# A change to a kernel

A Trainium2 kernel in Tile. Each change is traced through the code before it is run; then its result is given, and at the end why.

## The inputs

From the reference program:

~~~python
D_MODEL = 1024
BATCH = 1
SEQ = 256
DEPTH = 2
FOX_HEADS = 8
FOX_HEAD_DIM = 64
FOX_WIDTH = FOX_HEADS * FOX_HEAD_DIM
MLA_HEADS = 8
MLA_NOPE_DIM = 64
MLA_ROPE_DIM = 32
MLA_V_DIM = 64
MLA_WIDTH = MLA_HEADS * MLA_V_DIM
D_MIX = FOX_WIDTH + MLA_WIDTH
Q_LORA_RANK = 256
KV_LORA_RANK = 128
ROPE_THETA = 10000.0
IN_WIDTH = 3 * FOX_WIDTH + FOX_HEADS + Q_LORA_RANK + KV_LORA_RANK + MLA_ROPE_DIM
Q_BLOCK = 128
N_GROUPS = 8
EXPERTS_PER_GROUP = 4
N_EXPERTS = N_GROUPS * EXPERTS_PER_GROUP
TOP_K_IN_GROUP = 2
D_EXPERT = 256
EXPERT_BLOCK = 128
NORM_EPS = 1e-6
MIX_WIDTH = D_MODEL // 2
RET_HEAD_DIM = 128
RET_HEADS = MIX_WIDTH // RET_HEAD_DIM
RET_CHUNK = 128
ROPE_BASE = 10000.0
RWKV_HEAD_DIM = 64
RWKV_HEADS = MIX_WIDTH // RWKV_HEAD_DIM
DECAY_LORA = 64
AAA_LORA = 64
GATE_LORA = 128
CONV_WIDTH = 3
N_BRANCHES = 3
RET_COLS = 4 * MIX_WIDTH
RWKV_COLS = 3 * MIX_WIDTH + DECAY_LORA + AAA_LORA + GATE_LORA
CONV_COLS = 3 * MIX_WIDTH
N_GROUPS_2 = 4
TOP_K = 2
def setup_inputs(seed=0):
    out = dict(first_inputs(seed))
    for name, value in second_inputs(seed + 1).items():
        if name != "x":
            out[name + "_2"] = value
    return out
def setup_inputs(seed=0):
    import zlib
    import numpy as np
    out = dict(_drawn_inputs(seed))
    spreads = {}
    factors = {'q_norm': 2.889,
     'norm1_g_2': 3.206,
     'norm2_g_2': 3.994,
     'final_norm_g_2': 8.601,
     'b_ada_2': 2.672,
     'b_gate_2': 8.0,
     'ret_gn_g_2': 8.0,
     'rwkv_k_k_2': 17.804,
     'rwkv_gn_g_2': 29.979,
     'b_router_group_2': 22.755,
     'b_router_expert_2': 7.081}
    for name, (base, spread) in spreads.items():
        noise = np.random.default_rng([zlib.crc32(name.encode()), seed]).standard_normal(out[name].shape)
        drawn = base * np.exp(spread * noise) if base else spread * noise
        out[name] = __import__('jax').numpy.asarray(drawn.astype(out[name].dtype))
    for name, factor in factors.items():
        out[name] = (out[name] * factor).astype(out[name].dtype)
    return out
~~~

## The kernel

This version passes the check below. Parts that the changes do not touch are left out, as marked.

~~~python
import math
from contextlib import ExitStack, contextmanager, nullcontext
import numpy as np
import concourse.bass as bass
import concourse.tile as tile
from concourse import mybir
from concourse.bass import ds
F32 = mybir.dt.float32
BF = mybir.dt.bfloat16
F32R = mybir.dt.float32r
I32 = mybir.dt.int32
AF = mybir.ActivationFunctionType
OP = mybir.AluOpType
# ... lines 14 to 34 left out
P2, NP2 = _cols([("norm1", 8), ("norm2", 8), ("mu", 14)])
M2, NM2 = _cols([("b_gate", 24), ("ret_gn", 4), ("w0", 4),
                 ("a0", 4), ("k_k", 4), ("k_a", 4), ("r_k", 4), ("gn", 4), ("conv", 12), ("router", 8 * 36),
# ... lines 38 to 40 left out
C2, NC2 = _cols([("msn", 128), ("msk", 128), ("msl", 64), ("b1t", 64), ("b1l", 64), ("eye", 64), ("lev", 320),
                 ("sel2", 2), ("blk1", 128)])
# ... lines 43 to 56 left out
def consts2():
# ... lines 58 to 61 left out
    return fill(C2, NC2, dict(msn=np.concatenate([r < c, -1.0 * (r <= c)], 1), msk=np.concatenate([r < c, r <= c], 1),
                              msl=c < r, b1t=(r % 2 == 0) & (c == r + 1), b1l=(r % 2 == 1) & (c == r - 1), eye=r == c,
                              lev=np.concatenate(lev, 1), sel2=blk[:, ::64], blk1=blk))
# ... lines 65 to 99 left out
    def tile(self, shape, dt=F32, name=None):
        n, size = int(np.prod(shape[1:])), 2 if dt == BF else 1
        v = self.block[:shape[0], self.used:self.used + -(-n // size)]
        self.used += -(-n // size)
        if dt == BF:
            v = v.bitcast(BF)[:, :n]
        names = "abc"[:len(shape) - 1]
        return v.rearrange(f"p ({' '.join(names)}) -> p {' '.join(names)}", **dict(zip(names, shape[1:])))
class Stream:
# ... lines 109 to 111 left out
        self.pools, self.live, self.held = {}, {}, []
# ... lines 113 to 117 left out
    def pump(self):
        while self.next < len(self.seq):
            rings, parts = self.seq[self.next]
            ring = next((r for r in rings if r in self.pools and self.live[r] < self.pools[r][1]), None)
            if ring is None:
                return
            t = self.pools[ring][0].tile([128, 4096], F32, tag="w" + ring, name="w" + ring)
            for dst, src in parts:
                with self.tc.issue_after(self.last.ins) if self.last is not None else nullcontext():
                    self.last = self.engine.dma_start(dst(t), src)
# ... lines 128 to 135 left out
    def done(self, n=1):
        for _ in range(n):
# ... lines 138 to 140 left out
class Kernel:
# ... lines 142 to 146 left out
        self.offset = {}
# ... lines 148 to 179 left out
    def split(self, pool, src, shape, tags=("wh", "wl"), pool_every=0):
# ... lines 181 to 184 left out
        with self.after_norm():
            nc.scalar.copy(hv, src)
# ... lines 187 to 192 left out
        mm = self.nc.tensor.matmul
        mm(p, lhsT=lhs[0], rhs=rhs[0], start=first, stop=False)
        mm(p, lhsT=lhs[0], rhs=rhs[1], start=False, stop=False)
        self.last_mm = mm(p, lhsT=lhs[1], rhs=rhs[0], start=False, stop=last)
    def warm(self, p, n):
        rhs = self.ident_bf[:, None, :].to_broadcast([128, p.shape[1] // 128, 128])
        for _ in range(n):
# ... lines 200 to 214 left out
    def tok_units(self, pool, psum, w, n, x):
        ps = [psum.tile([128, n], F32, name="ptok", tag="mm") for _ in range(2)]
        for kk in range(4):
            ws = self.split(pool, w[:, 2 * kk:2 * kk + 2, :n], (2, 512)) if n == 512 else self.split_n(pool, w, kk, n)
            for j in range(2):
                k = 2 * kk + j
# ... lines 221 to 223 left out
            if kk < 3:
                yield
        return ps
    def split_n(self, pool, w, kk, n):
        nc = self.nc
        hi = pool.tile([128, 2, 512], F32R, name="wh", tag="wh", bufs=self.wbufs)
        lo = pool.tile([128, 2, 512], F32R, name="wl", tag="wl", bufs=self.wbufs)
        src = w[:, 2 * kk:2 * kk + 2, :n]
        with self.after_norm():
            nc.scalar.copy(hi[:, :, :n], src)
            nc.vector.tensor_tensor(lo[:, :, :n], src, hi[:, :, :n].bitcast(F32), op=OP.subtract)
        return hi, lo
    def split_slot(self, flat, src):
        nc = self.nc
        hi, lo = (flat(n, F32R).rearrange("p (c s) -> p c s", c=4) for n in ("xh", "xl"))
        nc.scalar.copy(hi, src)
        nc.vector.tensor_tensor(lo, src, hi.bitcast(F32), op=OP.subtract)
        return [(hi[:, c], lo[:, c]) for c in range(4)]
    def out_proj(self, pool, psum, work, mg, gate_row, part, tag="t5", bufs=4):
        for c in range(2):
            w = self.st.get().rearrange("p (k c) -> p k c", k=8)
            units = self.tok_units(pool, psum, w, 512, mg)
            for kk in range(3):
                next(units)
                if c and kk == 1:
# ... lines 249 to 275 left out
    def route_start(self, sb, psum, tag, wr, npart, bufs=1):
        self.rt = dict(wr=wr, n=wr.shape[2], ss=sb.tile([128, npart, 2], F32, name="rss"), part=0, npart=npart,
                       lt=psum.tile([128, 2, wr.shape[2]], F32, name="lt", tag=tag, bufs=bufs))
    def route_part(self, psum, tag, bufs, xT, junk, k0, nk):
# ... lines 280 to 284 left out
        for kk in range(0, nk, 2):
            p = psum.tile([128, 2, 2, 128], F32, name="pT", tag=tag, bufs=bufs)
            for i in range(2):
                for t in range(2):
                    k = k0 + kk + i
                    nc.tensor.transpose(p[:, i, t], self.H[:, t, 128 * k:128 * k + 128], self.ident)
            dst = xT[:, 256 * kk:256 * kk + 512]
            if kk % 4 == 0:
                nc.vector.tensor_copy(dst, p.rearrange("p i t s -> p (i t s)"))
            else:
                nc.scalar.copy(dst, p.rearrange("p i t s -> p (i t s)"))
            for i in range(2):
                for t in range(2):
                    k, o = k0 + kk + i, 256 * (kk + i) + 128 * t
                    self.last_lt = nc.tensor.matmul(rt["lt"][:, t], lhsT=xT[:, o:o + 128], rhs=rt["wr"][:, k], start=k == 0 and t == 0,
                                     stop=k == 7, skip_group_check=True)
    def route_end(self, sb, row):
        nc, rt = self.nc, self.rt
        ss = sb.tile([128, 2], F32, name="rms2")
        nc.vector.tensor_reduce(ss, rt["ss"].rearrange("p n t -> p t n"), axis=AX.X, op=OP.add)
        nc.vector.tensor_scalar(ss, ss, 1.0 / D, EPS, op0=OP.mult, op1=OP.add)
        self.rsqrt(sb, self.rstd, ss, 2)
        L = self.logits[:, :, :rt["n"]]
        nc.vector.tensor_tensor(L, rt["lt"], self.rstd[:, :, None].to_broadcast([128, 2, rt["n"]]), op=OP.mult)
        if row is not None:
            nc.vector.tensor_tensor(L, L, row[:, None, :].to_broadcast([128, 2, rt["n"]]), op=OP.add)
    def normed(self, sb, work, psum, flat, hold, gain, shift=None):
        nc = self.nc
        scaled = [flat("scaled"), flat("scaled")]
        r = self.row_rstd(sb, scaled)
        for c in range(2):
            cc = slice(512 * c, 512 * c + 512)
            nc.scalar.activation(scaled[0][:, cc], self.H[:, 0, cc], AF.Copy, scale=r[:, 0:1])
            self.norm_diag = nc.vector.tensor_scalar(scaled[1][:, cc], self.H[:, 1, cc], r[:, 1:2], None, op0=OP.mult)
        hs = hold.tile([128, 4, 4, 256], F32R, name="hT", tag="w" + self.hold)
        self.warm(psum[0].tile([128, 512], F32, name="pwarm", tag="mm"), 10)
        hi, lo = (hs[:, 0], hs[:, 2]), (hs[:, 1], hs[:, 3])
        out = []
        for kk in range(4):
            p = psum[kk % len(psum)].tile([128, 2, 2, 128], F32, name="pT", tag="mm")
            for i in range(2):
                for t in range(2):
                    k = 2 * kk + i
                    nc.tensor.transpose(p[:, i, t], scaled[t][:, 128 * k:128 * k + 128], self.ident)
            for i in range(2):
                k = 2 * kk + i
                h, l = hi[k // 4][:, k % 4], lo[k // 4][:, k % 4]
                src, g = p[:, i].rearrange("p t s -> p (t s)"), gain[:, k:k + 1]
                if shift is None:
                    self.norm_act = nc.scalar.activation(h, src, AF.Copy, scale=g)
                    self.norm_dve = nc.vector.scalar_tensor_tensor(l, src, g, h.bitcast(F32), op0=OP.mult, op1=OP.subtract)
# ... lines 336 to 342 stand in the diff
                        nc.vector.tensor_scalar(f, src, g, b, op0=OP.mult, op1=OP.add)
                    nc.vector.tensor_tensor(l, f, h.bitcast(F32), op=OP.subtract)
                out.append((h, l))
        return out
    def hold_slots(self, rings, n):
        for _ in range(n):
            self.st.add(rings, [])
    def add_moe_loads(self, blk, l, rings):
        gu, dn = self.a[f"gu{blk}_{l}"], self.a[f"dn{blk}_{l}"]
        whole = lambda t: t
        if blk == 1:
            for p in range(NE // 2):
                if p == MID[blk]:
                    self.hold_slots(rings, 2)
                if p == NE // 2 - 1:
                    rings = rings.replace("b", "")
                for ab in range(2):
                    w = 1024 if p == NE // 2 - 1 and ab else 4096
                    self.st.add(rings, [(lambda t, o=o, w=w: t[:, o:o + w], gu[2 * p + ab, :, o:o + w])
                                        for o in range(0, 4096, w)])
                cut = 2 if p == NE // 2 - 1 else 1
                self.st.add(rings, [(lambda t, o=o, w=w: t[:, o:o + w], dn[e, :, i * w:(i + 1) * w])
                                    for w in [2048 // cut] for a, e in enumerate((2 * p, 2 * p + 1)) for i in range(cut)
                                    for o in [2048 * a + i * w]])
        else:
            for e in range(NE):
                if e == MID[blk]:
                    self.hold_slots(rings, 3)
                if e == NE - 1:
                    rings = rings.replace("b", "")
                for i in range(2):
                    w = 1024 if e == NE - 1 and i else 4096
                    self.st.add(rings, [(lambda t, o=o, w=w: t[:, o:o + w], gu[e, i, :, o:o + w])
# ... lines 376 to 384 left out
        self.offset[name] = o
# ... lines 386 to 392 left out
    def rotary_tables(self, work, blk, name, n, out):
# ... lines 394 to 399 left out
        ang = work.tile([128, 2, n], F32, name="ang", tag="t5", bufs=3)
        for t in range(2):
            nc.vector.tensor_scalar(ang[:, t], inv[:, o:o + n], pf[:, t:t + 1], None, op0=OP.mult)
        k = work.tile([128, 2, n], F32, name="turns", tag="t5", bufs=3)
# ... lines 404 to 415 left out
    def rotate(self, pool, dst, x1, x2, cos, sin, shape, tag, bufs):
# ... lines 417 to 421 left out
        for d, u, v, op in ((dst[0], x1, x2, OP.subtract), (dst[1], x2, x1, OP.add)):
# ... lines 423 to 426 left out
    def add_mixer2_loads(self, l, rings):
        self.add_tiles(f"wm2_{l}", [n for _, _, n in mixer2_tiles()], rings)
# ... lines 429 to 436 left out
    def ada(self, sc, z, bias, mod, work, psum):
# ... lines 438 to 447 left out
        part = work.tile([128, 512], F32, name="adapart", tag="t5", bufs=3)
        nc.scalar.copy(part, pa)
# ... lines 450 to 454 left out
    def row_of(self, psum, dst, col, tag="mm"):
        nc = self.nc
        for c in range(2):
# ... lines 458 to 462 left out
            nc.scalar.copy(dst[:, 512 * c:512 * c + 512], p.rearrange("p a b -> p (a b)"))
    def mixer2(self, l, prm, mod, cs, nslot, hold, spare, spare_ring, late_ring, gs2, row):
        nc, tc = self.nc, self.tc
        norm1, mu = (prm[:, P2[n][0]:sum(P2[n])] for n in ("norm1", "mu"))
        cos, sin = cs
        with ExitStack() as ctx:
            slots = ctx.enter_context(tc.tile_pool(name="m2s", bufs=1, reuse_waits="tile"))
            early = ExitStack()
            eslots = early.enter_context(tc.tile_pool(name="m2e", bufs=nslot["s"], reuse_waits="tile", side="right"))
            sb = ctx.enter_context(tc.tile_pool(name="m2", bufs=1, reuse_waits="tile"))
            work = ctx.enter_context(tc.tile_pool(name="m2w", bufs=2, reuse_waits="tile"))
            psum = ctx.enter_context(tc.tile_pool(name="m2p", bufs=4, space=PSUM, reuse_waits="tile"))
            flat = lambda name, dt=F32, tag="s": (eslots if tag == "s" else slots).tile([128, 1024], dt, name=name, tag=tag,
                                                                                        bufs=nslot[tag])
            dflat = lambda name, dt=F32: flat(name, dt, "d")
            feat = lambda name, tag="s": flat(name, F32, tag).rearrange("p (c s) -> p c s", c=4)
            tokm = lambda name, tag="s": flat(name, F32, tag).rearrange("p (t d) -> p t d", t=2)
            t5 = lambda shape, name: work.tile(shape, F32, name=name, tag="t5", bufs=3)
            ch = lambda shape, name: psum.tile(shape, F32, name=name, tag="ch", bufs=2)
            par = sb.tile([128, NM2], F32, name="par")
            nc.scalar.dma_start(par, self.a["mix2"][l])
            pv = lambda name: par[:, M2[name][0]:M2[name][0] + M2[name][1]]
            xa, xb = (spare.tile([128, 4096], F32, name=n, tag="w" + spare_ring) for n in ("xa", "xb"))
            carve = Carve(xa).tile
            xslot = lambda i: xb[:, 1024 * i:1024 * i + 1024]
            xfeat = lambda i: xslot(i).rearrange("p (c s) -> p c s", c=4)
            cst = carve([128, NC2])
            nc.scalar.dma_start(cst, self.a["c2"])
            cv = lambda name: cst[:, C2[name][0]:C2[name][0] + C2[name][1]]
            smask = carve([128, 256])
            nc.gpsimd.memset(smask, 1.0)
            nc.gpsimd.memset(smask.rearrange("p (c s) -> p c s", s=64)[:, :, 0:1], 0.0)
            mu1 = sb.tile([128, 14], F32, name="mu1")
            nc.vector.tensor_scalar(mu1, mu, -1.0, 1.0, op0=OP.mult, op1=OP.add)
            gs = sb.tile([128, 8], F32, name="gs")
            nc.vector.scalar_tensor_tensor(gs, mod[:, 8:16], 1.0, norm1, op0=OP.add, op1=OP.mult)
            hT = self.normed(sb, work, [psum], flat, hold, gs, mod[:, 0:8])
            def next_w(n=512, k=8):
# ... lines 501 to 513 stand in the diff
                nc.vector.tensor_reduce(m, xv, axis=AX.X, op=OP.add)
                nc.vector.tensor_scalar(m, m, 1.0 / hd, None, op0=OP.mult)
                nc.vector.tensor_tensor(xv, xv, m[:, :, :, None].to_broadcast([128, 2, nh, hd]), op=OP.subtract)
                sq = tokm("hsq", tag)
                nc.scalar.activation(sq, x, AF.Square)
                va = work.tile([128, 2, nh], F32, name="hv", tag=f"hv{nh}")
                nc.vector.tensor_reduce(va, sq.rearrange("p t (h d) -> p t h d", h=nh), axis=AX.X, op=OP.add)
                nc.vector.tensor_scalar(va, va, 1.0 / hd, eps, op0=OP.mult, op1=OP.add)
                r = work.tile([128, 2, nh], F32, name="hr", tag=f"hr{nh}")
                self.rsqrt(work, r.rearrange("p t h -> p (t h)"), va.rearrange("p t h -> p (t h)"), 2 * nh)
                nc.vector.tensor_tensor(xv, xv, r[:, :, :, None].to_broadcast([128, 2, nh, hd]), op=OP.mult)
            mg = [feat("mg", "d"), feat("mg", "d")]
            def gates(br):
                gt = [feat("gt", "d"), feat("gt", "d")]
                for hc in range(2):
                    w = next_w()
                    for c in range(4):
                        b = pv("b_gate")[:, 8 * br + 4 * hc + c:8 * br + 4 * hc + c + 1]
                        nc.scalar.activation(gt[hc][:, c], fproj(w, c), AF.Sigmoid, bias=b)
                        if c == 3:
                            self.st.done()
                        yield
                return gt
            def branch(br, y, gt, first):
                ys = self.split_slot(dflat, y)
                w = next_w(1024, 4)
                for o2 in range(4):
                    ws = self.split(work, w[:, :, 256 * o2:256 * o2 + 256], (4, 256))
                    for i in range(2):
                        p = psum.tile([128, 256], F32, name="pbr", tag="mm")
                        for k in range(4):
                            self.mm3(p, [x[:, k, 128 * i:128 * i + 128] for x in ws], ys[k], k == 0, k == 3)
                        oc = 2 * o2 + i
                        g, m = gt[oc // 4][:, oc % 4], mg[oc // 4][:, oc % 4]
                        if first:
                            nc.vector.tensor_tensor(m, g, p, op=OP.mult)
                        else:
                            nc.vector.tensor_tensor(g, g, p, op=OP.mult)
                            nc.gpsimd.tensor_tensor(m, m, g, op=OP.add)
                    if o2 == 3:
                        self.st.done()
                    yield
            def dense():
                cv_ = feat("cv", "d")
                w = next_w()
                for c in range(4):
                    nc.scalar.copy(cv_[:, c], fproj(w, c))
                    yield
                self.st.done()
                w = next_w()
                for c in range(4):
                    nc.vector.tensor_tensor(cv_[:, c], cv_[:, c], fproj(w, c), op=OP.mult)
                    yield
                self.st.done()
                cvw = pv("conv").rearrange("p (i c) -> p i c", i=3)
                yc = feat("yc", "d")
# ... lines 570 to 576 stand in the diff
                    nc.vector.tensor_tensor(yc[:, c], yc[:, c], fproj(w, c), op=OP.mult)
                    yield
                self.st.done()
                gt = yield from gates(2)
                yield from branch(2, yc, gt, True)
                decay = feat("decay")
                nc.scalar.dma_start(decay, self.a["decay"].rearrange("p (h i) -> p h i", h=4))
                bc = lambda x, t: x[:, t:t + 1, :].to_broadcast([128, 4, 64])
                def rotated(name, ps):
                    dst = tokm(name)
                    for t, p in enumerate(ps):
                        p = p.rearrange("p (h d) -> p h d", h=4)
                        d = dst[:, t].rearrange("p (h d) -> p h d", h=4)
                        self.rotate(work, (d[:, :, :64], d[:, :, 64:]), p[:, :, :64], p[:, :, 64:], bc(cos, t), bc(sin, t),
                                    [4, 64], "t5", 3)
                    self.st.done()
                    return dst
                def flipped(name, src):
                    tr = feat(name)
                    for h in range(4):
                        p = ch([128, 256], "prt")
                        for t in range(2):
                            nc.tensor.transpose(p[:, 128 * t:128 * t + 128], src[:, t, 128 * h:128 * h + 128], self.ident)
                        nc.scalar.copy(tr[:, h], p)
                    return tr
                rq = rotated("rq", (yield from tproj(next_w())))
                yield
                rk = rotated("rk", (yield from tproj(next_w())))
                yield
                qT = flipped("rqT", rq)
                rv, rg = tokm("rv"), tokm("rg")
                for t, p in enumerate((yield from tproj(next_w()))):
                    nc.scalar.copy(rv[:, t], p)
# ... lines 610 to 619 left out
                def scores(h):
# ... lines 621 to 623 left out
                    sc = t5([128, 384], "rsc")
# ... lines 625 to 628 left out
                for h in range(4):
# ... lines 630 to 638 left out
                    nc.scalar.copy(ro[:, :, 128 * h:128 * h + 128], p)
# ... lines 640 to 643 left out
                yr = feat("yr", "t")
                for c in range(4):
# ... lines 646 to 648 left out
                    nc.vector.tensor_scalar(yr[:, c], p, pv("ret_gn")[:, c:c + 1], None, op0=OP.mult)
# ... lines 650 to 657 left out
            def fill(n):
                for _ in range(n):
# ... lines 660 to 662 left out
            wa = carve([128, 256])
# ... lines 664 to 668 left out
            nc.scalar.activation(wa[:64], wa[:64], AF.Tanh)
            def project(name, m0, tag="s"):
                dst = feat(name, tag)
                w = next_w()
                for c in range(4):
                    shifted(dst[:, c], w, c, m0 + c)
                self.st.done()
                return dst
            k_ = project("k", 4)
            wal = pv("wa_lora")
            lw, a_ = xfeat(2), feat("a")
            for c in range(4):
                cc = slice(128 * c, 128 * c + 128)
                p = ch([128, 256], "plw")
                nc.tensor.matmul(p, lhsT=wal[:64, cc], rhs=wa[:64], start=True, stop=True)
                nc.scalar.activation(lw[:, c], p, AF.Sigmoid, bias=pv("w0")[:, c:c + 1])
                p = ch([128, 256], "pla")
                nc.tensor.matmul(p, lhsT=wal[64:, cc], rhs=wa[64:], start=True, stop=True)
                nc.scalar.activation(a_[:, c], p, AF.Sigmoid, bias=pv("a0")[:, c:c + 1])
            wr = pv("router").rearrange("p (k c) -> p k c", k=8)
            with tc.issue_after(self.last_mm.ins):
                pw = ch([128, 36], "pshift")
                for k in range(8):
                    nc.tensor.matmul(pw, lhsT=mod[:, 24 + k:25 + k].to_broadcast([128, 128]), rhs=wr[:, k], start=k == 0,
                                     stop=k == 7)
                nc.vector.tensor_tensor(row, row, pw, op=OP.add)
                nc.vector.tensor_tensor(wr, wr, gs2[:, :, None].to_broadcast([128, 8, 36]), op=OP.mult)
            rate = -math.exp(-0.5)
            cum = feat("cum")
            for c in range(4):
                nc.vector.tensor_tensor_scan(cum[:, c], smask, lw[:, c], 0.0, op0=OP.mult, op1=OP.add)
            nc.vector.tensor_tensor(lw, cum, lw, op=OP.subtract)
# ... lines 701 to 707 stand in the diff
                for c in range(4):
                    nc.tensor.matmul(pn[:, t, 2 * c:2 * c + 2], lhsT=sq[:, c, 128 * t:128 * t + 128], rhs=cv("sel2"),
                                     start=True, stop=True)
            kn = carve([128, 2, 8])
            nc.vector.tensor_scalar(kn, pn, 1e-12, None, op0=OP.max)
            kr = carve([128, 2, 8])
            self.rsqrt(sb, kr.rearrange("p t h -> p (t h)"), kn.rearrange("p t h -> p (t h)"), 16)
            for c in range(4):
                nc.vector.tensor_scalar(sq[:, c], a_[:, c], -1.0, pv("k_a")[:, c:c + 1], op0=OP.add, op1=OP.mult)
            nc.vector.scalar_tensor_tensor(k_, sq, 1.0, k_, op0=OP.add, op1=OP.mult)
            kt = k_
            r_ = project("r", 0)
            pk = ch([8, 2, 128], "pk")
# ... lines 721 to 726 stand in the diff
                p = ch([128, 256], "pkr")
                for i in range(2):
                    h = 2 * c + i
# ... lines 730 to 736 stand in the diff
            for h in range(2):
# ... lines 738 to 764 stand in the diff
            m8 = lambda name: cv(name)[:, None, :].to_broadcast([128, 8, 64])
            half = [slice(0, 64), slice(64, 128)]
            pairs = [(c, i) for c in range(4) for i in range(2)]
            def matrices(ct):
                NA[ct], MB[ct] = j8(flat("NA")), j8(xslot(2 + ct))
                xy = tokm("XY")
                X[ct], Y[ct] = j8(xy[:, 0]), j8(xy[:, 1])
                for dst, kind, mask in ((NA[ct], 0, "msn"), (MB[ct], 1, "msk")):
                    for hf in range(2):
                        p = ch([128, 4, 128], "pmat")
                        for c, i in pairs:
                            q = 2 * ct + hf
                            kd = KRv[c // 2][half[i], c % 2, q].rearrange("p k s -> p (k s)")
                            nc.tensor.matmul(p[half[i], c], lhsT=(Bi, Ki)[kind][half[i], c, 64 * q:64 * q + 64], rhs=kd,
                                             start=True, stop=True)
                        nc.vector.tensor_tensor(dst[:, 4 * hf:4 * hf + 4], p,
                                                cv(mask)[:, None, :].to_broadcast([128, 4, 128]), op=OP.mult)
                p = ch([128, 8, 64], "pmat")
                for hf in range(2):
                    for c, i in pairs:
                        q = 2 * ct + hf
                        nc.tensor.matmul(p[half[i], 4 * hf + c], lhsT=KRv[c // 2][half[i], c % 2, q, 0],
                                         rhs=Bi[half[i], c, 64 * q:64 * q + 64], start=True, stop=True)
                na = NA[ct][:, :, :64]
                nc.vector.scalar_tensor_tensor(Y[ct], na, -1.0, m8("b1t"), op0=OP.mult, op1=OP.mult)
                nc.vector.tensor_tensor(Y[ct], Y[ct], m8("eye"), op=OP.add)
                nc.vector.scalar_tensor_tensor(X[ct], p, -1.0, m8("b1l"), op0=OP.mult, op1=OP.mult)
                nc.vector.tensor_tensor(X[ct], X[ct], m8("eye"), op=OP.add)
            def mm8(p, lhs, rhs):
                for j in range(8):
                    for i in range(2):
                        nc.tensor.matmul(p[half[i], j], lhsT=lhs[half[i], j], rhs=rhs[half[i], j], start=True, stop=True)
            Ws = [carve([128, 8, 64]) for _ in range(2)]
            def double(lev):
                W = Ws
                for ct in range(2):
                    p = ch([128, 8, 64], "pw")
                    mm8(p, NA[ct][:, :, :64], X[ct])
                    nc.vector.tensor_tensor(W[ct], p, cv("lev")[:, 64 * lev:64 * lev + 64][:, None, :].to_broadcast(
                        [128, 8, 64]), op=OP.mult)
                fill(1)
                if lev < 4:
                    for ct in range(2):
                        px = ch([128, 8, 64], "px")
                        mm8(px, Y[ct], W[ct])
                        nc.vector.tensor_tensor(X[ct], X[ct], px, op=OP.subtract)
                fill(1)
                for ct in range(2):
                    py = ch([128, 8, 64], "py")
                    mm8(py, W[ct], Y[ct])
                    nc.vector.tensor_tensor(Y[ct], Y[ct], py, op=OP.subtract)
            for ct in range(2):
# ... lines 817 to 823 stand in the diff
                    p = ch([128, 2, 4, 64], "ptr")
                    for hf in range(2):
                        q = 2 * t + hf
                        for c in range(4 if q < 3 or src is v_ else 0):
                            for i in range(2):
# ... lines 829 to 841 stand in the diff
                ct, hf = divmod(q, 2)
                S0, S1 = Sts[q % 2], Sts[(q + 1) % 2]
                nav, mbv = NA[ct][:, 4 * hf:4 * hf + 4], MB[ct][:, 4 * hf:4 * hf + 4]
                pyt = psum.tile([128, 4, 64], F32, name="pyt", tag="y", bufs=1)
                pr = psum.tile([128, 4, 64], F32, name="pr", tag="r", bufs=1)
                def acc(p, lhs, rhs, first):
                    for c, i in pairs:
                        nc.tensor.matmul(p[half[i], c], lhsT=lhs(c)[half[i]], rhs=rhs[half[i], c], start=first and c == 0,
                                         stop=not first, skip_group_check=True)
                kr = lambda k: lambda c: KRv[c // 2][:, c % 2, q, k]
                acc(pr, lambda c: mbv[:, c, :64], Vt[:, q], True)
                if q:
                    acc(pr, kr(0), S0, False)
                nc.vector.tensor_copy(R, pr)
                pu = psum.tile([128, 4, 64], F32, name="pu", tag="r", bufs=1)
                for c, i in pairs:
                    nc.tensor.matmul(pu[half[i], c], lhsT=Y[ct][half[i], 4 * hf + c], rhs=R[half[i], c], start=True, stop=True)
                fill(1)
                nc.vector.tensor_copy(U, pu)
                if q < 3:
# ... lines 862 to 872 stand in the diff
                    acc(pyt, kr(1), S0, False)
                nc.scalar.copy(ytv[:, q], pyt)
                fill(1)
            self.st.ring(spare_ring, spare, 2)
            self.st.pump()
            head_norm(yt.rearrange("p (t d) -> p t d", t=2), 8, 64, 64e-5, "s")
            yw = feat("yw", "t")
            for c in range(4):
                p = ch([128, 256], "pyT")
                for q in range(4):
                    for i in range(2):
                        nc.tensor.matmul(p[half[i], 64 * q:64 * q + 64], lhsT=ytv[:, q, c], rhs=self.ident[:, half[i]],
                                         start=True, stop=True)
                nc.vector.scalar_tensor_tensor(yw[:, c], p, pv("gn")[:, c:c + 1], bon[:, c], op0=OP.mult, op1=OP.add)
                p = ch([128, 256], "pg")
                nc.tensor.matmul(p, lhsT=pv("g_lora")[:, 128 * c:128 * c + 128], rhs=gd, start=True, stop=True)
                nc.vector.tensor_tensor(yw[:, c], yw[:, c], p, op=OP.mult)
            late.append(yw)
            fill(1000)
            g1 = dflat("g1")
            self.row_of(psum, g1, mod[:, 16:24])
            ms = self.split_slot(dflat, mg[0]) + self.split_slot(dflat, mg[1])
            junk = flat("junk", F32, "t")
            self.route_start(sb, psum, "y", wr, 2)
            part = lambda c: self.route_part(psum, "ch", 2, flat("rT", F32, "t"), junk, 4 * c, 4)
            self.out_proj(work, psum, work, ms, g1, part, bufs=3)
            self.route_end(sb, row)
    def mixer1(self, l, prm, cst, bf, cs, nslot, hold, early, filler):
        nc, tc = self.nc, self.tc
        pv = lambda name: prm[:, P1[name][0]:P1[name][0] + P1[name][1]]
        cos, sin = cs
        with ExitStack() as ctx:
            slots = ctx.enter_context(tc.tile_pool(name="m1s", bufs=nslot, reuse_waits="tile"))
            sb = ctx.enter_context(tc.tile_pool(name="m1", bufs=1, reuse_waits="tile"))
            work = ctx.enter_context(tc.tile_pool(name="m1w", bufs=2, reuse_waits="tile"))
            flat = lambda name, dt=F32: slots.tile([128, 1024], dt, name=name, tag="s")
            feat = lambda name: flat(name).rearrange("p (c s) -> p c s", c=4)
# ... lines 910 to 914 left out
            hT = self.normed(sb, work, [psum, att], flat, hold, pv("attn_norm"))
            wA = self.st.get()[:, :8 * 424].rearrange("p (k c) -> p k c", k=8)
            A = sb.tile([128, 2, 424], F32, name="A")
            for t, p in enumerate(self.tok_proj(work, psum, wA, 424, hT)):
                nc.scalar.copy(A[:, t], p)
# ... lines 920 to 948 left out
            qT, kT, fv = feat("fqT"), feat("fkT"), tokm("fv")
            def fox_feat(dst, sc):
                w = self.st.get().rearrange("p (k c) -> p k c", k=8)
                for c in range(4):
                    nc.scalar.activation(dst[:, c], self.feat_proj(work, psum, w, c, hT), AF.Copy, scale=sc)
                self.st.done()
            gens = []
            def fill(n):
                for _ in range(n):
# ... lines 958 to 960 left out
            def fill_ada():
                for _ in range(2):
# ... lines 963 to 966 left out
            junk = work.tile([128, 256], F32, name="junk", tag="t5", bufs=3)
            for t in range(2):
                for i, (c0, n) in enumerate(((8, 256), (264, 128))):
                    with tc.issue_after(ln.ins):
                        nc.scalar.activation(junk[:, :n], A[:, t, c0:c0 + n], AF.Square, scale=n ** -0.5,
# ... lines 972 to 980 left out
            for i, (dst, c0, g) in enumerate(((cqT[:, 0], 8, pv("q_norm")[:, 0:1]), (cqT[:, 1], 136, pv("q_norm")[:, 1:2]),
                                              (ckT, 264, pv("kv_norm")))):
# ... lines 983 to 985 left out
                nc.vector.tensor_scalar(dst, p.rearrange("p t s -> p (t s)"), g, None, op0=OP.mult)
            kpe = work.tile([128, 2, 4, 32], F32, name="kpe", tag="t5", bufs=3)
            self.rotate(work, (kpe[:, :, 0, 0:16], kpe[:, :, 0, 16:32]), A[:, :, 392:408], A[:, :, 408:424], cos, sin,
                        [2, 16], "t5", 3)
# ... lines 990 to 1003 left out
            wr = pv("router").rearrange("p (k c) -> p k c", k=8)
            nc.vector.tensor_tensor(wr, wr, pv("ffn_norm")[:, :, None].to_broadcast([128, 8, 40]), op=OP.mult)
            qn, kn, mv = feat("qn"), feat("kn"), tokm("mv")
            qrT = sb.tile([128, 2, 256], F32, name="qrT")
            def latent():
                def feat_major(dst, lhs, rhs):
# ... lines 1010 to 1012 left out
                    nc.scalar.copy(dst, p)
# ... lines 1014 to 1021 left out
                qr = work.tile([128, 2, 8, 32], F32, name="qr", tag="t5", bufs=3)
                pq4 = pq.rearrange("p t (h d) -> p (t h) d", h=8)
                qr4 = qr.rearrange("p t h d -> p (t h) d")
                for t in range(2):
                    hh = slice(8 * t, 8 * t + 8)
                    bc = lambda x: x[:, t:t + 1, :].to_broadcast([128, 8, 16])
                    self.rotate(work, (qr4[:, hh, :16], qr4[:, hh, 16:]), pq4[:, hh, :16], pq4[:, hh, 16:], bc(cos),
                                bc(sin), [8, 16], "t5", 3)
# ... lines 1030 to 1048 left out
            def attention(psum, V, gain, scores, scale, ready):
                hi, lo = (flat(n, F32R).rearrange("p (c s) -> p c s", c=4) for n in ("mixh", "mixl"))
                sm = work.tile([128, 2, 8], F32, name="sm")
                def finish(pr, ox):
# ... lines 1053 to 1056 left out
                    nc.scalar.activation(hi[:, pr], p, AF.Copy, scale=g)
# ... lines 1058 to 1068 left out
                for pr in range(4):
                    P = [work.tile([128, 384], F32, name=f"P{i}") for i in range(2)]
                    nm = work.tile([128, 2, 2], F32, name="nm")
                    for i in range(2):
                        for t, (q, c) in enumerate(span):
                            nc.vector.tensor_reduce(nm[:, i, t:t + 1], ps[i][:, c], axis=AX.X, op=OP.max)
                        nc.vector.tensor_scalar(nm[:, i], nm[:, i], -scale, None, op0=OP.mult)
                        for t, (q, c) in enumerate(span):
                            nc.scalar.activation(P[i][:, c], ps[i][:, c], AF.Exp, bias=nm[:, i, t:t + 1], scale=scale,
# ... lines 1078 to 1080 left out
                    for i in range(2):
# ... lines 1082 to 1085 left out
                        (nc.scalar.copy if i else nc.vector.tensor_copy)(PT[i], pt)
# ... lines 1087 to 1100 left out
                    sq = work.tile([128, 2, 2, 64], F32, name="sq", tag="t5", bufs=3)
                    nc.scalar.activation(sq, ox, AF.Square, scale=0.125)
# ... lines 1103 to 1127 left out
            attention(att, fv, pv("fox_out"), fox_scores, 1.0, lambda pr, h, l: mixed.append((h, l)))
# ... lines 1129 to 1161 left out
            attention(att, mv, pv("mla_out"), mla_scores, 96.0 ** -0.5, ready)
            junk = work.tile([128, 512], F32, name="junk", tag="t5", bufs=3)
# ... lines 1164 to 1189 left out
        m1, m2 = (small.tile(groups, F32, name=n) for n in ("m1", "m2"))
# ... lines 1191 to 1201 left out
        nc.vector.tensor_reduce(m2, el2, axis=AX.X, op=OP.max)
        tt(sel, ig, gi[:, :, None].to_broadcast(groups), op=OP.is_equal)
        c2 = small.tile(every, F32, name="c2")
        tt(c2, el2, spread(m2), op=OP.is_equal)
# ... lines 1206 to 1253 left out
    def gather(self, psum, xg, disp, gain, shift, w, both=False):
        nc = self.nc
        for half in range(2):
# ... lines 1257 to 1262 left out
            for i in range(4):
                k = 4 * half + i
                g, b = gain[:, k:k + 1], 0.0 if shift is None else shift[:, k:k + 1]
                if both and i % 2:
                    nc.vector.tensor_scalar(xg[:, k], p[:, i], g, b, op0=OP.mult, op1=OP.add)
                else:
                    nc.scalar.activation(xg[:, k], p[:, i], AF.Identity, scale=g, bias=b)
# ... lines 1270 to 1278 left out
    def moe(self, blk, l, gain, shift, gate_col, nring, final):
        nc, tc = self.nc, self.tc
        iota = self.c("iota1")
        with ExitStack() as ctx:
            self.ring(ctx, "b", nring)
            sb = ctx.enter_context(tc.tile_pool(name="moe", bufs=1, reuse_waits="tile"))
# ... lines 1285 to 1311 left out
            def combine(q):
# ... lines 1313 to 1317 left out
                nc.scalar.copy(P, pt)
# ... lines 1319 to 1324 left out
            if gate_col is not None:
# ... lines 1326 to 1350 left out
            def down(u, dn, pgu):
# ... lines 1352 to 1354 left out
                Y = state[q][2]
# ... lines 1356 to 1369 left out
                for ab, e in enumerate(es):
                    for jo in range(4):
                        dst, src = Y[32 * e:32 * e + 32, 256 * jo:256 * jo + 256], pd[32 * jo:32 * jo + 32, ab]
                        if gate_row is None:
                            nc.vector.tensor_copy(dst, src)
                        else:
                            g = gate_row[32 * jo:32 * jo + 32, 256 * jo:256 * jo + 256]
                            nc.vector.tensor_tensor(dst, src, g, op=OP.mult)
            def spilled(slots):
                Y = work.tile([128, D], F32, name="Y", bufs=1)
# ... lines 1380 to 1389 left out
            for u in range(units):
# ... lines 1391 to 1393 left out
                if u == MID[blk]:
                    combine(q - 1)
                    slots = [self.st.get() for _ in range(2 if blk == 1 else 3)]
                    spilled(slots)
                    self.st.done(len(slots))
                gus = [self.st.get() for _ in range(2)]
                dn = self.st.get()
                if u == units - 1 and final is not None:
# ... lines 1402 to 1415 left out
            if final is not None:
                small = [G[:, 0, 2 * i:2 * i + 2] for i in range(3)]
                self.final_norm(block, block[:, 3 * D:], small, blk == 2)
    def add_out(self, work, p, t, c, gate_row, tag="ygate", bufs=2):
        nc = self.nc
        h = self.H[:, t, 512 * c:512 * c + 512]
        if gate_row is None:
# ... lines 1423 to 1474 left out
    def overflow_fetch(self, blk, l, sb, work, psum, slots, tables, gain, shift, b):
# ... lines 1476 to 1478 left out
        sl = slice(0, 1) if b is None else ds(b, 1)
        pcol = sb.tile([128, 2, 1], F32, name="pcol")
        nc.vector.tensor_copy(pcol, ptab[:, :, sl])
        gcol = sb.tile([128, 2, 1], F32, name="gcol")
        nc.vector.tensor_copy(gcol, gtab[:, :, sl])
        ecol = sb.tile([1, 1], I32, name="ecol")
        nc.vector.tensor_copy(ecol, eid[:, sl])
        ev = nc.values_load(ecol[0:1, 0:1], min_val=0, max_val=NE - 1)
        gu, dn = self.a[f"gu{blk}_{l}"], self.a[f"dn{blk}_{l}"]
# ... lines 1488 to 1496 left out
        nc.vector.tensor_tensor(gdo, disp, gcol.to_broadcast([128, 2, CAP]), op=OP.mult)
# ... lines 1498 to 1504 left out
        nc.scalar.copy(P, pt)
        return tiles, d, xo, P
    def overflow_block(self, blk, work, psum, acc, fetched, Y, gate_row):
        nc = self.nc
        tiles, d, xo, P = fetched
# ... lines 1510 to 1534 left out
        for jo in range(4):
            dst, src = Yo[:, 256 * jo:256 * jo + 256], pd[32 * jo:32 * jo + 32]
            if gate_row is None:
                nc.vector.tensor_copy(dst, src)
            else:
                nc.vector.tensor_tensor(dst, src, gate_row[32 * jo:32 * jo + 32, 256 * jo:256 * jo + 256], op=OP.mult)
# ... lines 1541 to 1544 left out
    def final_block(self, blk, gain):
        ring = next(r for r, (_, cap) in self.st.pools.items() if self.st.live[r] < cap and r in ("aq" if blk == 1 else "cyfs"))
# ... lines 1547 to 1551 left out
    def final_norm(self, block, junk, small, last):
# ... lines 1553 to 1560 left out
        nc.scalar.activation(self.H[:, 0], gained[0], AF.Copy, scale=r[:, 0:1])
# ... lines 1562 to 1565 left out
    def run(self):
# ... lines 1567 to 1569 left out
        prm2 = g.tile([128, 2, NP2], F32, name="prm2")
# ... lines 1571 to 1580 left out
        with ExitStack() as ctx:
# ... lines 1582 to 1600 left out
            cv = lambda name: c1[:, C1[name][0]:C1[name][0] + C1[name][1]]
            cmask = prms.tile([128, 128], BF, name="cmask")
            nc.gpsimd.tensor_copy(cmask, cv("cmask"))
            sel = prms.tile([24, 8], BF, name="sel24")
            nc.gpsimd.tensor_copy(sel, cv("sel24")[:24])
            nc.vector.tensor_tensor(self.tri_bf, cv("tri_i"), self.ident, op=OP.subtract)
            cst = (cv("tri_i"), self.c("one").to_broadcast([128, 128]), cmask, sel)
# ... lines 1608 to 1626 left out
            prms = ctx.enter_context(tc.tile_pool(name="prm2", bufs=1, reuse_waits="tile"))
# ... lines 1628 to 1631 left out
                gs2 = prms.tile([128, 8], F32, name="gs2")
# ... lines 1633 to 1644 left out
def _pack(inp):
# ... lines 1646 to 1654 left out
    prm1, prm2 = np.zeros((2, 128, NP1), np.float32), np.zeros((2, 128, NP2), np.float32)
    mix2 = np.zeros((2, 128, NM2), np.float32)
    def put(dst, table, l, name, v):
        c, n = table[name]
        dst[l, :, c:c + n] = v
# ... lines 1660 to 1662 left out
    for l in range(2):
# ... lines 1664 to 1666 left out
        o[f"wm2_{l}"] = np.concatenate([lay(x[n][l][c] if n == "w_branch_2" else x[n][l][:, c[0]:c[1]])
                                        for n, c, _ in mixer2_tiles()])
        for name, src in (("attn_norm", "attn_norm"), ("q_norm", "q_norm"), ("kv_norm", "kv_norm"),
                          ("fox_out", "fox_out_norm"), ("mla_out", "mla_out_norm"), ("ffn_norm", "ffn_norm")):
            put(prm1, P1, l, name, _feat(x[src][l]))
        put(prm1, P1, l, "router", router(x["w_group"], x["w_router"], l))
        for name, src in (("norm1", "norm1_g"), ("norm2", "norm2_g"), ("b_gate", "b_gate"), ("ret_gn", "ret_gn_g"),
                          ("mu", "rwkv_mu"), ("w0", "rwkv_w0"), ("a0", "rwkv_a0"), ("k_k", "rwkv_k_k"),
                          ("k_a", "rwkv_k_a"), ("r_k", "rwkv_r_k"), ("gn", "rwkv_gn_g"), ("conv", "conv_w")):
# ... lines 1676 to 1701 left out
~~~

## The check

Each version is built for the chip and then run in the instruction-level simulator with its race detector on. The run must end, and the outputs must be finite and agree with the reference within bounds. A version can fail by a data race, a semaphore race, a deadlock, NaN or inf, wrong values, a read of memory that it has not written, or a refusal by the build. The simulator fills memory that was never written with NaN and refuses most reads of bytes that still belong to an earlier tile. Tile gives a tile its slot at its first write; tiles of one tag take their slots in the order in which the code first writes them, while other ready work may be reordered; a deadlock over slots is found when the kernel is built.

## Change 1, to the kernel above

~~~diff
--- before.py
+++ after.py
@@ -336,7 +336,7 @@
                 else:
                     b = shift[:, k:k + 1]
                     nc.scalar.activation(h, src, AF.Identity, scale=g, bias=b)
-                    f = work.tile([128, 256], F32, name="hf", tag="shm")
+                    f = work.tile([128, 256], F32, name="hf", tag="t5", bufs=3)
                     if i:
                         nc.scalar.activation(f, src, AF.Identity, scale=g, bias=b)
                     else:
@@ -501,13 +501,14 @@
                 return self.st.get()[:, :k * n].rearrange("p (k c) -> p k c", k=k)
             fproj = lambda w, c: self.feat_proj(work, psum, w, c, hT)
             tproj = lambda w: self.tok_units(work, psum, w, 512, hT)
+            moved = [sb.tile([128, 256], F32, name="shm") for _ in range(2)]
+            for m in moved:
+                nc.gpsimd.memset(m[:, :1], 0.0)
             def shifted(dst, w, c, mc):
                 p = fproj(w, c)
-                m = work.tile([128, 256], F32, name="shm", tag="shm")
-                nc.scalar.activation(m, p, AF.Copy, scale=mu[:, mc:mc + 1])
-                nc.vector.scalar_tensor_tensor(dst[:, 1:], p[:, 1:], mu1[:, mc:mc + 1], m[:, :255], op0=OP.mult,
-                                               op1=OP.add)
-                nc.vector.tensor_scalar(dst[:, :1], p[:, :1], mu1[:, mc:mc + 1], None, op0=OP.mult)
+                m = moved[mc % 2]
+                nc.scalar.activation(m[:, 1:], p[:, :255], AF.Copy, scale=mu[:, mc:mc + 1])
+                nc.vector.scalar_tensor_tensor(dst, p, mu1[:, mc:mc + 1], m, op0=OP.mult, op1=OP.add)
             def head_norm(x, nh, hd, eps, tag):
                 xv = x.rearrange("p t (h d) -> p t h d", h=nh)
                 m = work.tile([128, 2, nh], F32, name="hm", tag=f"hm{nh}")
@@ -570,7 +571,7 @@
                 w = next_w()
                 for c in range(4):
                     u = cv_[:, c]
-                    nc.vector.tensor_scalar(yc[:, c], u, cvw[:, 2, c:c + 1], None, op0=OP.mult)
+                    nc.scalar.activation(yc[:, c], u, AF.Copy, scale=cvw[:, 2, c:c + 1])
                     for i, d in ((1, 1), (0, 2)):
                         nc.vector.scalar_tensor_tensor(yc[:, c, d:], u[:, :256 - d], cvw[:, i, c:c + 1], yc[:, c, d:],
                                                        op0=OP.mult, op1=OP.add)
@@ -701,7 +702,7 @@
             nc.scalar.activation(lw, lw, AF.Exp, scale=rate)
             kk, sq = feat("kk"), xfeat(3)
             for c in range(4):
-                nc.vector.tensor_scalar(kk[:, c], k_[:, c], pv("k_k")[:, c:c + 1], None, op0=OP.mult)
+                nc.scalar.activation(kk[:, c], k_[:, c], AF.Copy, scale=pv("k_k")[:, c:c + 1])
             nc.scalar.activation(sq, kk, AF.Square)
             pn = ch([128, 2, 8], "pn")
             for t in range(2):
@@ -721,6 +722,10 @@
             for t in range(2):
                 nc.tensor.transpose(pk[:, t], kr[:, t], self.ident)
             v_ = project("v", 8, "t")
+            bon = feat("bon", "t")
+            for c in range(4):
+                nc.vector.scalar_tensor_tensor(bon[:, c], r_[:, c], pv("r_k")[:, c:c + 1], kt[:, c], op0=OP.mult,
+                                               op1=OP.mult)
             krT = carve([8, 256])
             nc.vector.tensor_copy(krT, pk.rearrange("p t s -> p (t s)"))
             for c in range(4):
@@ -730,7 +735,7 @@
                     nc.tensor.matmul(p[64 * i:64 * i + 64], lhsT=self.ident[:8, h:h + 1].to_broadcast([8, 64]), rhs=krT,
                                      start=True, stop=True)
                 nc.vector.tensor_tensor(kk[:, c], kk[:, c], p, op=OP.mult)
-            nc.gpsimd.tensor_tensor(a_, a_, kk, op=OP.mult)
+            nc.vector.tensor_tensor(a_, a_, kk, op=OP.mult)
             KR = [xslot(0), xslot(1)]
             KRv = [x.rearrange("p (c q k s) -> p c q k s", c=2, q=4, k=2) for x in KR]
             by_chunk = lambda x, h: x[:, 2 * h:2 * h + 2].rearrange("p c (q s) -> p c q s", q=4)
@@ -738,27 +743,19 @@
                 nc.vector.tensor_tensor(KRv[h][:, :, :, 0], by_chunk(kk, h), by_chunk(lw, h), op=OP.mult)
             e = feat("e")
             nc.scalar.activation(e, cum, AF.Exp, scale=-rate)
-            Ki, Bi = feat("Ki"), feat("Bi")
+            feat("u0"), feat("u1")
+            Ki, Bi = kt, a_
             nc.vector.tensor_tensor(Bi, a_, e, op=OP.mult)
             nc.vector.tensor_tensor(Ki, kt, e, op=OP.mult)
             e = feat("e")
             nc.scalar.activation(e, cum, AF.Exp, scale=rate)
             for h in range(2):
                 nc.vector.tensor_tensor(KRv[h][:, :, :, 1], by_chunk(r_, h), by_chunk(e, h), op=OP.mult)
-            for c in range(4):
-                nc.vector.scalar_tensor_tensor(r_[:, c], r_[:, c], pv("r_k")[:, c:c + 1], kt[:, c], op0=OP.mult,
-                                               op1=OP.mult)
-            lamc, nlam = (sb.tile([128, 4, 4], F32, name=n) for n in ("lamc", "nlam"))
+            lamc = sb.tile([128, 4, 4], F32, name="lamc")
             nc.vector.tensor_copy(lamc, e[:, :, 63::64])
-            nc.vector.tensor_scalar(nlam, lamc, -1.0, None, op0=OP.mult)
-            for dst, src, lam in ((kt, Ki, lamc), (a_, Bi, nlam)):
-                dst, src = (x.rearrange("p c (q s) -> p (c q) s", q=4) for x in (dst, src))
-                nc.vector.tensor_tensor(dst, src, lam.rearrange("p c q -> p (c q)")[:, :, None].to_broadcast([128, 16, 64]),
-                                        op=OP.mult)
-            bon = feat("bon", "t")
             for c in range(4):
                 p = ch([128, 256], "pbon")
-                nc.tensor.matmul(p, lhsT=cv("blk1"), rhs=r_[:, c], start=True, stop=True)
+                nc.tensor.matmul(p, lhsT=cv("blk1"), rhs=bon[:, c], start=True, stop=True)
                 nc.vector.tensor_tensor(bon[:, c], v_[:, c], p, op=OP.mult)
             NA, MB, X, Y = ([None] * 2 for _ in range(4))
             j8 = lambda x: x.rearrange("p (j x) -> p j x", j=8)
@@ -817,7 +814,7 @@
                 matrices(ct)
             tokp = lambda name: flat(name).rearrange("p (q c x) -> p q c x", q=4, c=4)
             toks = []
-            for name, src in (("Vt", v_), ("Kt", kt), ("Bt", a_)):
+            for name, src in (("Vt", v_), ("Kt", Ki), ("Bt", Bi)):
                 dst = tokp(name)
                 toks.append(dst)
                 for t in range(2):
@@ -829,13 +826,13 @@
                                 nc.tensor.matmul(p[half[i], hf, c], lhsT=src[:, c, 64 * q:64 * q + 64],
                                                  rhs=self.ident[:, half[i]], start=True, stop=True)
                     n = 2 if not t or src is v_ else 1
-                    nc.scalar.copy(dst[:, 2 * t:2 * t + n], p[:, :n])
+                    nc.scalar.activation(dst[:, 2 * t:2 * t + n], p[:, :n], AF.Copy, scale=-1.0 if src is Bi else 1.0)
                 fill(1)
             Vt, Kt, Bt = toks
             for lev in range(5):
                 double(lev)
             Sts = [carve([128, 4, 64]) for _ in range(2)]
-            R, U, sl = (carve([128, 4, 64]) for _ in range(3))
+            R, U = (carve([128, 4, 64]) for _ in range(2))
             yt = flat("yt")
             ytv = yt.rearrange("p (q c v) -> p q c v", q=4, c=4)
             for q in range(4):
@@ -862,11 +859,10 @@
                     pz = ch([128, 4, 64], "pz")
                     acc(pz, lambda c: Kt[:, q, c], Vt[:, q], True)
                     acc(pz, lambda c: Bt[:, q, c], U, False)
+                    lam = lamc[:, :, q:q + 1].to_broadcast([128, 4, 64])
                     if q:
-                        nc.gpsimd.tensor_tensor(sl, S0, lamc[:, :, q:q + 1].to_broadcast([128, 4, 64]), op=OP.mult)
-                        nc.vector.tensor_tensor(S1, sl, pz, op=OP.add)
-                    else:
-                        nc.vector.tensor_copy(S1, pz)
+                        nc.vector.tensor_tensor(S1, S0, pz, op=OP.add)
+                    nc.vector.tensor_tensor(S1, S1 if q else pz, lam, op=OP.mult)
                 acc(pyt, lambda c: mbv[:, c, 64:], Vt[:, q], True)
                 acc(pyt, lambda c: nav[:, c, 64:], U, False)
                 if q:
~~~

### Trace

1. Inventory, in the diff's order.
- `normed`: `hf` leaves tag `shm` of `work` for tag `t5`, bufs=3.
- `shifted`: two tiles named `shm`, [128, 256] fp32, now come from `sb` (bufs=1). Column 0 of each is memset once on GpSimd. The activation writes `m[:, 1:]` from `p[:, :255]`, and one full-width vector op writes `dst`.
- `dense`: the `yc` tap-2 product moves to ScalarE.
- `kk` product moves to ScalarE.
- `bon` (tag `t`) is made right after `v_` and holds r·r_k·k.
- `a_ * kk` moves from GpSimd to VectorE.
- `Ki, Bi = kt, a_` in place; `feat("u0"), feat("u1")` are called and never written. `nlam` and the lam-scaled copies go; `blk1` matmul reads `bon`.
- `Kt`, `Bt` come from `Ki`, `Bi`, with scale -1 for `Bi`.
- `sl` goes; the state becomes (S0 + pz)·lam on VectorE.

2. `hf` in `t5`. The tile is 1 KiB, and `t5` already carries [128, 384] (`rsc`) with bufs=3 from the same pool, so size and bufs agree. Per k, `hf` is written by ScalarE or VectorE, then read by the subtract into `l`; it dies there. In `normed`'s mixer2 call nothing else printed holds a `t5` tile across the loop. No fault here.

3. The `shm` tiles: which slots do they get? The lines are `moved = [sb.tile([128, 256], F32, name="shm") for _ in range(2)]` and `tc.tile_pool(name="m2", bufs=1, reuse_waits="tile")`. No `tag` and no `bufs` is passed, so the default tag applies. What is that default when a name is given? The kernel before the change had `lamc, nlam = (sb.tile([128, 4, 4], F32, name=n) for n in ("lamc", "nlam"))` in this same pool: one call site, two tiles live together (`nlam` was computed from `lamc`, and `lamc` was read on into the chunk loop). They were in separate slots, so the tag follows the name. Here both names are `shm`: one tag, one slot. If the tag instead came from the assigned variable, it would again be shared by both tiles, since one call makes both.

4. What order do the slots then need? First trip of `for m in moved`: the memset of `moved[0]` takes the only slot. Second trip: the memset of `moved[1]` is its first write and must wait until `moved[0]` is released, after all accessors of `moved[0]`. Those are every `shifted` call with even `mc`.
The printed calls: `project("k", 4)` gives mc 4..7, `project("r", 0)` gives mc 0..3, `project("v", 8, "t")` gives mc 8..11. The last printed even one is mc=10, in the `v` projection.

5. Could the even calls simply run ahead, release `moved[0]`, and let `moved[1]` follow? Walk the odd calls. At mc=4, `p` is projected, `moved[0]` is written and read. At mc=5, `p` is projected, and the activation writes `moved[1][:, 1:]`, which overlaps no byte of the memset but needs the slot; it cannot go. The PSUM tile of mc=5 stays held, since both its readers (the activation, and the `scalar_tensor_tensor` that reads `m`) wait. mc=6 passes; mc=7 holds a second PSUM tile. `r` then adds mc=1 and mc=3: four held tiles. mc=9 would be a fifth before mc=10.
The printed PSUM pool has default bufs=4, `ch` with 2, `y` with 1, `r` with 1: eight banks, all there are. The tag of `feat_proj` is left out, but no tag in this pool has more than four buffers. So after mc 5, 7, 1, 3 the ring is full and the projection of mc=9 has no slot; tiles of one tag are first written in code order, so mc=10 cannot be projected either. `moved[0]`'s last access waits on mc=10, and mc=9 waits on `moved[1]`. The cycle is closed whatever the other ready work does.

6. A second edge confirms it. `project` calls `self.st.done()` after each four chunks, and the weight's release needs the matmuls only, so that alone would not block. But the chain from `k_` (incomplete at columns of mc 5 and 7) through `kk`, `pn` and `pk` also stalls: `pn` matmuls hold a `ch` slot while waiting for `sq`. Nothing in this direction releases `moved[0]`; the deadlock is independent of it.

7. Values in `shifted`, apart from the slot. Column 0 of `m` would be 0, so `dst[:, 0] = p·mu1`; columns 1..255 get p[s-1]·mu plus p[s]·mu1. The same result as before. The vector op has one PSUM tensor input, `p`, with `m` in SBUF, which the Trainium skill's PSUM page allows (at most one tensor input from PSUM).

8. `bon`. `bon[:, c]` is written from `r_` and `kt` before `Ki` overwrites `kt` in place, and Tile tracks that write-after-read. The matmul reads `bon[:, c]`, then the vector op overwrites the same chunk after it. Correct.

9. State. Before: S1 = lam·S0 + Σ(lam·Ki)v − Σ(lam·Bi)u. Now `Kt` = Ki, `Bt` = −Bi, and (S0 + pz)·lam is the same sum; for q=0, pz·lam. For q=1 the add writes S1 and the next op multiplies S1 in place, same indexing. `Ki` and `Bi` are read by `matrices` before and by the transposes after, and nothing overwrites them between. Values agree.

10. `feat("u0"), feat("u1")` get no slot without a first write; how the builder treats an unwritten tile is not shown. The ScalarE moves of `yc` and `kk` have [128, 1] scales in SBUF and are legal.

11. Weighing. The values of the rewritten arithmetic hold. The fault met first is the slot wait: two tiles named `shm` in a bufs=1 pool, both in use until the last projections, with the second one's memset waiting on the first one's release. It is certain on every schedule and would be found at build. The remaining doubt is the builder's default tag, which the `lamc`/`nlam` pair settles well enough. Forecast: deadlock.

Verdict before the run: it deadlocks (chance of passing: 5 in 100).

### Result

The version deadlocked.

~~~text
DeadlockException: Deadlock detected!
Tile gs2_13653 (needed by I-13654, InstTensorScalarPtr from kernel.py::1630) is waiting for a slot of tag 'gs2' (without tag= or offset=, a tile's tag is its name) of pool 'prm2' (bufs=1); all of that tag's slots are held by gs2_6816.
Tile shm_6928 (needed by I-6930, InstMemset from kernel.py::506) is waiting for a slot of tag 'shm' (without tag= or offset=, a tile's tag is its name) of pool 'm2' (bufs=1); all of that tag's slots are held by shm_6927.
Tile pfeat_7255 (needed by I-7260, InstMatmult from kernel.py::194) is waiting for a slot of tag 'mm' of pool 'm2p' (bufs=4); all of that tag's slots are held by pfeat_6965, pfeat_7032, pfeat_7094, pfeat_7224.
Tile wh_7324 (needed by I-7326, InstTensorCopy from kernel.py::186) is waiting for a slot of tag 'wh' (without tag= or offset=, a tile's tag is its name) of pool 'm2w' (bufs=2); all of that tag's slots are held by wh_7256, wh_7287.
Tile wc_7447 (needed by I-7448, InstDMACopy from kernel.py::127) is waiting for a slot of tag 'wc' (without tag= or offset=, a tile's tag is its name) of pool 'ringc' (bufs=3); all of that tag's slots are held by wc_6996, wc_7125, wc_7317.
If the tiles on a line above must be live at the same time, raise bufs= for their tag or give some of them another tag.
  line 1693, in kernel: with tile.TileContext(nc, schedule_with_timeline_sim=True) as tc:
~~~

## Trying a fix

Steps 3 to 5 found this fault: I-6930, the memset at line 506, wants a slot for shm_6928 while shm_6927 holds the only `shm` slot of `m2`. The four held pfeat tiles are step 5's full `mm` ring. Both tiles need their own slot.

~~~diff
--- before.py
+++ after.py
@@ -502,5 +502,5 @@
             fproj = lambda w, c: self.feat_proj(work, psum, w, c, hT)
             tproj = lambda w: self.tok_units(work, psum, w, 512, hT)
-            moved = [sb.tile([128, 256], F32, name="shm") for _ in range(2)]
+            moved = [sb.tile([128, 256], F32, name=f"shm{i}") for i in range(2)]
             for m in moved:
                 nc.gpsimd.memset(m[:, :1], 0.0)
~~~

The names `shm0` and `shm1` give two tags with one slot each, so neither memset waits for the other tile and the projections drain. The second slot costs 1 KiB per partition, while the two `shm` buffers of 1 KiB in `work` and the `nlam` tile went away, so space should hold. The main doubts are the earlier `bon` in tag `t`, whose slot count is left out, and the never-written `u0` and `u1`. The arithmetic holds, so a pass is likely. Chance of passing: 83 in 100.

The patched version passed the check.

The pass confirms that one tag per `moved` tile removes the deadlock, and that the unwritten `u0` and `u1`, the earlier `bon` and the space total all pass the check. The patch cures the fault. It adds no order and gives up no part of the change, and the printed code shows no second place to mend. The change's other hunks were not tested alone, and the patched version was not run on a chip.

## Why change 1 failed

Without `tag=` or `offset=`, "a tile's tag is its name", as the message states, and pool `m2` has bufs=1. Two tiles of one name that stay in use together there cannot both have a slot.

Before the change, `shifted` made a fresh `shm` tile in `work`, with bufs=2, on each call. Its last use was in that same call, so its slot came free without waiting for later projections.

On a chip. The build stops while the instructions are being ordered, so no program exists and nothing reaches a chip.

The trace in hindsight. Steps 3 to 5 decided it: one tag, one slot, even and odd tiles in use together.

Step 6 is false in "`pn` matmuls hold a `ch` slot while waiting for `sq`". A slot is given at the first write, and that matmul is `pn`'s first write, so a waiting one holds nothing. The message lists no `ch` wait. Step 6 is also false in "the weight's release needs the matmuls only". The `wh` tiles in the message are written by the copy in `split`, which reads the weight tile, and the matmuls read the split tiles. The weight's release therefore needs the split's reads.

Step 5 is false in naming mc=9 as the first stuck projection. By its own count mc 5, 7, 1 and 3 fill all four slots, so mc=8, which comes before it, already has none. The count itself rests on the printed calls only. `mu` has 14 columns and mc 12 and 13 are not printed, so an earlier chunk is likely the stuck one.

The failing run settles the doubt of steps 3 and 11 about the default tag. The patched version still has `feat("u0"), feat("u1")` and passed, which settles step 10's doubt for this check: the builder accepts the two unwritten tiles. No second fault showed.

To carry over. When a per-call tile becomes several persistent tiles, check that every tag has at least as many slots as it has tiles in use together. Without `tag=` or `offset=` the name is the tag, so give such tiles different names or tags, or raise `bufs=` for the tag they share.
